# A change to a kernel

A Trainium2 kernel in raw Bass. Each change is traced through the code before it is run; then its result is given, and at the end why.

## The inputs

From the reference program:

~~~python
D_MODEL = 1024
BATCH = 1
SEQ = 512
DEPTH = 2
N_MIXERS = 2
N_ATTN_LAYERS = (DEPTH + 1) // 2
N_RWKV_LAYERS = DEPTH // 2
HEAD_DIM = 64
N_HEADS = D_MODEL // HEAD_DIM
N_META = 16
BLOCK = 128
D_FF = ((-(-8 * D_MODEL // 3)) + 255) // 256 * 256
DECAY_LORA = max(32, int(round(1.8 * D_MODEL ** 0.5 / 32)) * 32)
AAA_LORA = max(32, int(round(1.8 * D_MODEL ** 0.5 / 32)) * 32)
MV_LORA = max(32, int(round(1.3 * D_MODEL ** 0.5 / 32)) * 32)
GATE_LORA = max(32, int(round(0.6 * D_MODEL ** 0.8 / 32)) * 32)
RMS_EPS = 1e-6
GN_EPS = 64e-5
L2_EPS = 1e-12
kernel_name = 'hybrid_stickbreak_rwkv7_block'
_drawn_inputs = setup_inputs
def setup_inputs(seed: int = 0) -> dict:
    key = jax.random.key(seed)
    ks = jax.random.split(key, 32)
    D, H, N, F = D_MODEL, N_HEADS, HEAD_DIM, D_FF
    NA, NR = N_ATTN_LAYERS, N_RWKV_LAYERS
    def nrm(k, shape, scale):
        return jax.random.normal(k, shape, jnp.float32) * scale
    return {
        'x': nrm(ks[0], (BATCH, SEQ, D), 1.0),
        'meta_tokens': nrm(ks[1], (N_META, D), 1.0),
        'attn_norm': 1.0 + nrm(ks[2], (NA, D), 0.05),
        'w_qkv': nrm(ks[3], (NA, D, 3 * D), D ** -0.5),
        'w_o_attn': nrm(ks[4], (NA, D, D), D ** -0.5),
        'rwkv_norm': 1.0 + nrm(ks[5], (NR, D), 0.05),
        'rwkv_mu': jax.random.uniform(ks[6], (NR, 6, D), jnp.float32),
        'w_rkv': nrm(ks[7], (NR, 3, D, D), D ** -0.5),
        'w_o_rwkv': nrm(ks[8], (NR, D, D), D ** -0.5),
        'w0': jax.random.uniform(ks[9], (NR, D), jnp.float32, minval=-6.5, maxval=-1.5),
        'w1': nrm(ks[10], (NR, D, DECAY_LORA), D ** -0.5),
        'w2': nrm(ks[11], (NR, DECAY_LORA, D), DECAY_LORA ** -0.5),
        'a0': nrm(ks[12], (NR, D), 0.1),
        'a1': nrm(ks[13], (NR, D, AAA_LORA), D ** -0.5),
        'a2': nrm(ks[14], (NR, AAA_LORA, D), AAA_LORA ** -0.5),
        'v0': 1.0 + nrm(ks[15], (NR, D), 0.1),
        'v1': nrm(ks[16], (NR, D, MV_LORA), D ** -0.5),
        'v2': nrm(ks[17], (NR, MV_LORA, D), MV_LORA ** -0.5),
        'g1': nrm(ks[18], (NR, D, GATE_LORA), D ** -0.5),
        'g2': nrm(ks[19], (NR, GATE_LORA, D), GATE_LORA ** -0.5),
        'k_k': 0.85 + nrm(ks[20], (NR, D), 0.05),
        'k_a': 1.0 + nrm(ks[21], (NR, D), 0.05),
        'r_k': nrm(ks[22], (NR, H, N), 0.1),
        'ln_x_w': 1.0 + nrm(ks[23], (NR, D), 0.05),
        'ln_x_b': nrm(ks[24], (NR, D), 0.01),
        'ffn_norm': 1.0 + nrm(ks[25], (DEPTH, D), 0.05),
        'w_ffn_in': nrm(ks[26], (DEPTH, D, 2 * F), D ** -0.5),
        'w_ffn_out': nrm(ks[27], (DEPTH, F, D), F ** -0.5),
        'final_norm': 1.0 + nrm(ks[28], (D,), 0.05),
    }
def setup_inputs(seed=0):
    import zlib
    import numpy as np
    out = dict(_drawn_inputs(seed))
    spreads = {}
    factors = {'w1': 2.951,
     'w2': 2.902,
     'a0': 3.776,
     'v0': 72.452,
     'k_k': 2.712,
     'ln_x_w': 2.853,
     'ln_x_b': 8.0,
     'v1': 2.739,
     'v2': 2.753}
    for name, (base, spread) in spreads.items():
        noise = np.random.default_rng([zlib.crc32(name.encode()), seed]).standard_normal(out[name].shape)
        drawn = base * np.exp(spread * noise) if base else spread * noise
        out[name] = jnp.asarray(drawn.astype(out[name].dtype))
    for name, factor in factors.items():
        out[name] = (out[name] * factor).astype(out[name].dtype)
    return out
~~~

## The kernel

This version passes the check below. Parts that the changes do not touch are left out, as marked.

~~~python
import math
import concourse.bass as bass
from concourse import mybir
from concourse.alu_op_type import AluOpType as ALU
from contextlib import ExitStack
F32 = mybir.dt.float32
F32R = mybir.dt.float32r
ACT = mybir.ActivationFunctionType
ds = bass.ds
P = 128
D = 1024
T = 528
META = 16
SEQ = T - META
KT = D // P
HALF = T // 2
# ... lines 17 to 24 left out
GROUPS = SEQ // P
C = 64
# ... lines 27 to 34 left out
INPUTS = ['x', 'meta_tokens', 'attn_norm', 'w_qkv', 'w_o_attn', 'rwkv_norm', 'rwkv_mu', 'w_rkv', 'w_o_rwkv',
          'w0', 'w1', 'w2', 'a0', 'a1', 'a2', 'v0', 'v1', 'v2', 'g1', 'g2', 'k_k', 'k_a', 'r_k', 'ln_x_w', 'ln_x_b',
          'ffn_norm', 'w_ffn_in', 'w_ffn_out', 'final_norm']
VECTORS = [('attn_norm', 0), ('rwkv_norm', 0), ('mu', 0), ('mu', 1), ('mu', 2), ('mu', 3), ('mu', 4), ('mu', 5),
# ... lines 39 to 46 left out
def flat(ap):
    return ap.rearrange("p a b -> p (a b)")
def setup(nc, d, ctx):
# ... lines 50 to 56 left out
    k.res = k.sb("res", [P, KT, T])
# ... lines 58 to 64 left out
    k.ident = k.sb("ident", [P, P])
    k.ones = k.sb("ones", [P, P])
    k.vec = k.sb("vec", [P, len(VECTORS), KT])
    k.rstd = k.sb("rstd", [P, T])
    k.eps = k.sb("eps", [P, 3])
    k.psg = ctx.enter_context(nc.psum_tensor("psg", [P, 4, 512], F32))
    k.psx = ctx.enter_context(nc.psum_tensor("psx", [P, 4, 512], F32))
# ... lines 72 to 79 left out
    k.x_hi, k.x_lo = (k.sb(n, [P, KT, T], F32R) for n in ("x_hi", "x_lo"))
# ... lines 81 to 84 left out
def vcol(k, name, which=0):
    n = VECTORS.index((name, which))
    return lambda m: k.vec[:, n, ds(m, 1)]
def load_unit(k, sp, j, src, kt):
    rows, _, cols = src.shape
    sp.dma_start(k.raw[j][0:rows, 0:kt, 0:cols], src).then_inc(k.raw_loaded[j].h, 16)
# ... lines 91 to 95 left out
class Gemm:
    def __init__(self, src, kt, bodies, fresh=False):
        self.src, self.kt, self.bodies = src, kt, bodies
        self.fresh = fresh
def gemm_sync(k, sp, g, nxt):
    def load_body(i, at, stage):
        for j in range(2):
            sp.wait_ge(k.lo_ready[j].h, k.bodies + i + 1)
            load_unit(k, sp, j, stage.src(at, j), stage.kt)
# ... lines 105 to 109 left out
def halves(k, j):
    return k.psg[:, 2 * j:2 * j + 2, 0:k.half]
def begin_at(k, t0):
    k.t0, k.half = t0, (T - t0) // 2
def as_halves(ap):
    return ap.rearrange("p o (a b) -> p (o a) b", a=2)
def live(k, ap, m):
    return as_halves(ap[:, ds(m, 1), k.t0:T])
PIECES = [(0, 0, 512, 0, META), (1, 0, 400, 1, 128), (1, 400, 32, 0, 0), (2, 0, 272, 2, 256), (2, 272, 144, 3, 384),
          (2, 416, 16, 4, 512)]
BANK_AT = [0, 512, 944]
SCORES = 1376
# ... lines 122 to 127 stand in the diff
    return slice(BANK_AT[bank] + col + skip, BANK_AT[bank] + col + width)
class Attention:
    def __init__(self, k, d, nxt):
        self.k, self.d, self.nxt = k, d, nxt
# ... lines 132 to 143 stand in the diff
        k = self.k
        b = State()
        area = Area(k.nc, k.high_base, SBUF_END)
        b.o_hi, b.o_lo = (area.tile(f"o_{n}", [P, KT, T], F32R) for n in ("hi", "lo"))
        b.o_end = area.at
        b.tok = area.tile("tok", [P, 5, D])
        b.rows = area.tile("rows", [P, 2, P])
        b.sq = [area.tile(f"x_sq{q}", [P, T]) for q in range(2)]
        b.acc = area.tile("x_acc", [P, T])
# ... lines 153 to 158 left out
        b.att = b.rest
        self.b = b
        return b
    def banks(self, i):
        k = self.k
        if i == 0:
            return k.psg[:, 0, 0:HALF], k.psg[:, 1, 0:HALF]
        return k.psg[:, 3, 0:HALF], k.psx[:, 3, 0:HALF]
    def scores(self, hp, which):
# ... lines 168 to 190 stand in the diff
        sp.wait_ge(self.v_saved.h, 16 * PAIRS)
    def scalar(self, act):
        k, d, b, nc = self.k, self.d, self.b, self.k.nc
        gain = vcol(k, 'attn_norm')
        for n, (name, which) in enumerate(VECTORS):
            src = d['rwkv_mu'][0] if name == 'mu' else d[name]
            if name == 'final_norm':
                src = src.rearrange("(a f) -> a f", a=1)
            if name == 'r_k':
# ... lines 200 to 210 stand in the diff
            if m >= 2:
                act.wait_ge(self.acc_r.h, m - 1)
            nc.scalar.activation(b.sq[m % 2][:], k.res[:, m, :], ACT.Square).then_inc(self.sq_r.h, 1)
        unit_hi(k, act, 2, KT)
        act.wait_ge(self.sum_d.h, 1)
        nc.scalar.activation(k.rstd[:].rearrange("p (a b) -> p a b", a=2), k.psx[:, 0:2, 0:HALF], ACT.Ln, scale=1.0 / D,
                             bias=k.eps[:, 0:1]).then_inc(self.rs_r.h, 1)
        act.wait_ge(self.rs_r.h, 1)
        nc.scalar.activation(k.rstd[:], k.rstd[:], ACT.Exp, scale=-0.5).then_inc(self.rs_r.h, 1)
        def exponent(p, hp, which):
            n = 4 * p + 2 * hp + which
            act.wait_ge(self.clip_r.h, n + 1)
            part = self.part(b.rest[hp], which)
            nc.scalar.activation(part, part, ACT.Exp).then_inc(self.exp_r.h, 1)
        def logarithm(p, hp, which):
            n = 4 * p + 2 * hp + which
            act.wait_ge(self.exp_r.h, n + 1)
            part = self.part(b.rest[hp], which)
            nc.scalar.activation(part, part, ACT.Ln, bias=k.eps[:, 1:2]).then_inc(self.ln_r.h, 1)
        def rest_high(p, hp, which):
            n = 4 * p + 2 * hp + which
# ... lines 232 to 234 left out
            nc.scalar.activation(self.part(b.rest_hi[hp], which), self.part(b.rest[hp], which), ACT.Copy)\
                .then_inc(self.rhi_r.h, 1)
        def attend(p, hp):
            act.wait_ge(self.later_d.h, 2 * p + hp + 1)
            for which in range(2):
                nc.scalar.activation(self.part(b.att[hp], which), self.scores(hp, which), ACT.Exp).then_inc(self.att_r.h, 1)
        for p in range(PAIRS):
# ... lines 242 to 258 left out
            if not last:
                unit_hi(k, act, 3 * p + 5, KT)
            act.wait_ge(self.out_d.h, p + 1)
            nc.scalar.activation(b.o_hi[:, p, META:T], k.psg[:, 0, :], ACT.Copy)
            nc.scalar.activation(b.o_hi[:, p, 0:META], k.psg[:, 1, 0:META], ACT.Copy).then_inc(self.ohi_r.h, 1)
    def part(self, t, which):
        banks, width, cols = NEAR[which]
        return t[:, cols].rearrange("p (a b) -> p a b", b=width)
# ... lines 267 to 278 stand in the diff
                                           ALU.subtract).then_inc(self.xl_r.h, 1)
        def evict(i, c):
            cols = slice(c * HALF, c * HALF + HALF)
            ps = self.banks(i)[c]
            if c == 0:
                dve.wait_ge(self.half_d.h, i + 1)
            else:
                dve.wait_ge(k.unit_done[i % 2].h, i // 2 + 1)
            freed = self.half_r if c == 0 else k.psum_free[i % 2]
            p, which = i // 3, i % 3
            if which == 0:
                nc.vector.scalar_tensor_tensor(b.q[:, cols], ps, HD ** -0.5, k.rstd[:, cols], ALU.mult,
                                               ALU.mult).then_inc(freed.h, 1)
            elif which == 1:
# ... lines 293 to 297 left out
        def clip(p, hp, which):
            if which == 0:
                dve.wait_ge(self.z_d.h, 2 * p + hp + 1)
            if p and which == 0:
                dve.wait_ge(self.out_d.h, p)
            nc.vector.tensor_scalar(self.part(b.rest[hp], which), self.scores(hp, which), EXP_MAX, None,
                                    ALU.min).then_inc(self.clip_r.h, 1)
        def softplus(p, hp, which):
            dve.wait_ge(self.ln_r.h, 4 * p + 2 * hp + which + 1)
            part = self.part(b.rest[hp], which)
            nc.vector.tensor_tensor(part, part, self.scores(hp, which), ALU.max).then_inc(self.rest_r.h, 1)
        def rest_low(p, hp):
            n = 4 * p + 2 * hp + 1
# ... lines 311 to 327 stand in the diff
        evict(0, 1)
        evict(1, 0)
        evict(1, 1)
        for p in range(PAIRS):
            last = p == PAIRS - 1
            unit_lo(k, dve, 3 * p + 3, KT)
            clip(p, 0, 0)
            clip(p, 0, 1)
# ... lines 336 to 351 left out
            nc.vector.tensor_copy(b.vtok[:, 0:4, :], k.psx[:, 0, :].rearrange("p (g f) -> p g f", g=4))
            nc.vector.tensor_copy(b.vtok[0:META, 4, :], k.psx[0:META, 1, 0:P]).then_inc(self.vt_r.h, 1)
# ... lines 354 to 357 left out
            nc.vector.tensor_tensor(b.o_lo[:, p, 0:META], k.psg[:, 1, 0:META], b.o_hi[:, p, 0:META].bitcast(F32), ALU.subtract)
            nc.vector.tensor_tensor(b.o_lo[:, p, META:T], k.psg[:, 0, :], b.o_hi[:, p, META:T].bitcast(F32),
# ... lines 360 to 362 left out
    def gpsimd(self, pool):
# ... lines 364 to 366 left out
        nc.gpsimd.memset(k.ident[:], 0.0).then_inc(self.const_r.h, 1)
        nc.gpsimd.memset(k.ones[:], 1.0).then_inc(self.const_r.h, 1)
        nc.gpsimd.memset(k.eps[:, 0:1], RMS_EPS).then_inc(self.const_r.h, 1)
        nc.gpsimd.memset(k.eps[:, 1:2], 1.0).then_inc(self.const_r.h, 1)
        nc.gpsimd.memset(k.eps[:, 2:3], GN_EPS).then_inc(self.const_r.h, 1)
        pool.wait_ge(self.const_r.h, 5)
        nc.gpsimd.affine_select(out=k.ident[:], in_=k.ident[:], compare_op=ALU.not_equal, fill=1.0, base=0,
                                pattern=[[-1, P]], channel_multiplier=1).then_inc(self.const_r.h, 1)
        nc.gpsimd.memset(b.work[0][:], 0.0).then_inc(self.made_r.h, 1)
        nc.gpsimd.memset(b.work[1][:], -1.0).then_inc(self.made_r.h, 1)
        nc.gpsimd.memset(b.work[2][:], -1.0).then_inc(self.made_r.h, 1)
        nc.gpsimd.memset(b.vtok[:, 4, :], 0.0).then_inc(self.made_r.h, 1)
        nc.gpsimd.memset(b.kk[:, T:5 * P], 0.0).then_inc(self.made_r.h, 1)
        pool.wait_ge(self.made_r.h, 5)
        nc.gpsimd.affine_select(out=b.work[0][:], in_=b.work[0][:], compare_op=ALU.is_gt, fill=MASKED, base=0,
                                pattern=[[1, P]], channel_multiplier=-1).then_inc(self.made_r.h, 1)
        nc.gpsimd.affine_select(out=b.work[1][:], in_=b.work[1][:], compare_op=ALU.is_ge, fill=0.0, base=0,
                                pattern=[[-1, P]], channel_multiplier=1).then_inc(self.made_r.h, 1)
        pool.wait_ge(self.made_r.h, 7)
        pool.wait_ge(self.const_r.h, 6)
        nc.gpsimd.tensor_copy(b.neg[:], b.work[0][:])
        nc.gpsimd.tensor_copy(b.tri[:], b.work[1][:])
        nc.gpsimd.tensor_copy(b.minus[:], b.work[2][:])
# ... lines 390 to 396 stand in the diff
        for p in range(PAIRS):
            for hp in range(2):
                n = 4 * p + 2 * hp
                pool.wait_ge(self.rhi_r.h, n + 1)
                nc.gpsimd.tensor_tensor(self.part(b.rest_lo[hp], 0), self.part(b.rest[hp], 0),
# ... lines 402 to 416 stand in the diff
            hi, lo = k.x_hi[:, t, c * HALF:c * HALF + HALF], k.x_lo[:, t, c * HALF:c * HALF + HALF]
            for n, (w, x) in enumerate(((k.w_hi[j], hi), (k.w_hi[j], lo), (k.w_lo[j], hi))):
                done = mm(out, w[:, t, :], x, start=t == 0 and n == 0, stop=t == KT - 1 and n == 2)
            if t == KT - 1:
                done.then_inc(self.half_d.h if c == 0 else k.unit_done[j].h, 1)
        def half(i, c):
            if c == 0:
                pe.wait_ge(k.lo_ready[i % 2].h, i // 2 + 1)
# ... lines 425 to 429 left out
        def z(p):
# ... lines 431 to 435 left out
            for bank, col, width, key, t0 in PIECES:
                for hp, ps in enumerate((k.psg, k.psx)):
                    rows = slice(HD * hp, HD * hp + HD)
                    mm(ps[:, bank, col:col + width], b.kk[rows, key * P:key * P + P], b.q[rows, t0:t0 + width],
                       start=col == 0, stop=True, skip_group_check=True)
            for hp, ps in enumerate((k.psg, k.psx)):
                for bank, col, width, key, t0 in PIECES:
                    skip = t0 - key * P
                    size = min(width, P - skip)
                    done = mm(ps[:, bank, col:col + size], b.ident_r[:], b.neg[:, skip:skip + size], start=False, stop=True,
                              skip_group_check=True)
                done.then_inc(self.z_d.h, 1)
        def later(p, hp):
            ps = (k.psg, k.psx)[hp]
            pe.wait_ge(self.rlo_near.h, 2 * p + hp + 1)
            pe.wait_ge(self.rlo_far.h, 2 * p + hp + 1)
            for a, (bank, col, width, key, t0) in enumerate(PIECES):
                for r in (b.rest_hi[hp], b.rest_lo[hp]):
                    mm(ps[:, bank, col:col + width], b.tri[:], r[:, piece_cols(a)], start=False, stop=True,
                       skip_group_check=True)
            for a, (bank, col, width, key, t0) in enumerate(PIECES):
                for c, (_, _, width2, key2, t2) in enumerate(PIECES):
                    if key2 > key and a != 2:
                        at = col + t2 - t0
                        for r in (b.rest_hi[hp], b.rest_lo[hp]):
                            done = mm(ps[:, bank, at:at + width2], b.minus[:], r[:, piece_cols(c)], start=False, stop=True,
                                      skip_group_check=True)
            done.then_inc(self.later_d.h, 1)
        def turn_v(p):
            self.wait_freed(pe, 3 * p + 2)
            pe.wait_ge(self.att_r.h, 4 * p + 4)
            for g in range(5):
                size = P if g < 4 else META
                out = k.psx[:, 0, g * P:g * P + P] if g < 4 else k.psx[0:META, 1, 0:P]
                done = nc.tensor.transpose(out, b.v[:, g * P:g * P + size], k.ident[:])
            done.then_inc(self.vt_d.h, 1)
        def values(p):
            pe.wait_ge(self.vt_r.h, p + 1)
            for a, (bank, col, width, key, t0) in enumerate(PIECES):
                for hp in range(2):
                    rows = slice(HD * hp, HD * hp + HD)
                    if a != 2:
                        mm(k.psg[rows, 0, t0 - META:SEQ], b.vtok[:, key, rows], b.att[hp][:, piece_cols(a)], start=a == 0,
                           stop=a == 5, skip_group_check=True)
            for hp in range(2):
                rows = slice(HD * hp, HD * hp + HD)
                at = piece_cols(2).start
                done = mm(k.psg[rows, 1, 0:META], b.vtok[:, 0, rows], b.att[hp][:, at:at + META], start=True, stop=True,
# ... lines 484 to 496 stand in the diff
            if t < KT:
# ... lines 498 to 516 stand in the diff
            half(3 * p + 2, 0)
            half(3 * p + 2, 1)
            if fill:
                half(3 * p + 3, 0)
            later(p, 0)
            later(p, 1)
            if fill:
                half(3 * p + 3, 1)
            turn_v(p)
# ... lines 526 to 551 left out
def columns(w, rows, at):
    r0, n = rows
    view = w[r0 * P:(r0 + n) * P, :].rearrange("(t p) c -> p t c", p=P)
    return lambda i, j: view[:, :, ds(at(i, j) * P, P)]
# ... lines 556 to 559 left out
        out.append(Gemm(columns(w_in, (0, KT), lambda i, j, half=half: j * FT + half * FHALF + i), KT, FHALF,
                        fresh=fresh and half == 0))
        out.append(Gemm(columns(w_out, (half * FHALF, FHALF), lambda i, j: 2 * i + j), FHALF, KT // 2))
    return out
def unit_load(k, sp, u, src, kt):
    j = u % 2
    sp.wait_ge(k.lo_ready[j].h, u // 2)
    load_unit(k, sp, j, src, kt)
# ... lines 568 to 576 left out
def unit_products(k, pe, u, rows, spans, x_hi, x_lo, first, last):
    j = u % 2
    for c, (at, size) in enumerate(spans):
        for t in rows:
            hi, lo = x_hi[:, t, at:at + size], x_lo[:, t, at:at + size]
            for n, (w, x) in enumerate(((k.w_hi[j], hi), (k.w_hi[j], lo), (k.w_lo[j], hi))):
                done = k.nc.tensor.matmul(k.psg[:, 2 * j + c, 0:size], w[:, t, :], x,
                                          start=t == first and n == 0, stop=t == last and n == 2)
    return done
MLP_UNITS = KT + 2 * (2 * FHALF + KT)
class Mlp:
    def __init__(self, k, n, wo, stages, nxt):
        self.k, self.n, self.nxt, self.tail = k, n, nxt, n == 1
        self.u0 = 2 * k.bodies
        self.spans = [(0, HALF), (HALF, HALF)] if n == 0 else [(META, SEQ)]
        self.t0 = self.spans[0][0]
        self.size = self.spans[0][1]
        self.gain = vcol(k, 'ffn_norm', n)
        self.srcs = [(wo.src(m // 2, m % 2), KT) for m in range(KT)]
        for half in range(2):
            g_in, g_out = stages[2 * half], stages[2 * half + 1]
            self.srcs += [(g_in.src(r, j), KT) for r in range(FHALF) for j in range(2)]
            self.srcs += [(g_out.src(m // 2, m % 2), FHALF) for m in range(KT)]
        if nxt is not None:
            self.srcs += [(nxt.src(0, j), nxt.kt) for j in range(2)]
        self.units = MLP_UNITS
        if self.tail:
            self.turned, self.copied, self.diag_r, self.left_r, self.right_r = (
                k.sem("t_" + x) for x in ("turned", "copied", "diag", "left", "right"))
        else:
            self.half_d, self.half_r = k.sem("half_done"), k.sem("half_added")
        names = ("sq", "sums_in", "x_hi", "x_lo", "sum", "rs", "sig", "act", "prod", "mid_hi", "mid_lo")
        (self.sq_r, self.acc_r, self.xh_r, self.xl_r, self.sum_r, self.rs_r, self.sg_r, self.p_r,
         self.prod_r, self.mh_r, self.ml_r) = (k.sem(f"m{n}_" + x) for x in names)
    def cols(self, t):
        return t[:, self.t0:T].rearrange("p (a b) -> p a b", b=self.size)
    def psum(self, j):
        return self.k.psg[:, 2 * j:2 * j + len(self.spans), 0:self.size]
# ... lines 615 to 628 left out
    def sync(self, sp):
        for i in range(2, len(self.srcs)):
            src, kt = self.srcs[i]
            unit_load(self.k, sp, self.u0 + i, src, kt)
# ... lines 633 to 638 left out
    def scalar(self, act, b):
        k, nc = self.k, self.k.nc
        nc.scalar.preload_act_table_set("natural_log_exp_and_others")
        for m in range(KT):
            self.hi(act, m + 2)
            self.wait_freed(act, m)
            nc.scalar.activation(b.x_hi[:, m, self.t0:T], k.res[:, m, self.t0:T], ACT.Copy,
                                 scale=self.gain(m)).then_inc(self.xh_r.h, 1)
            if m >= 2:
                act.wait_ge(self.acc_r.h, m - 1)
            nc.scalar.activation(b.sq[m % 2][:, self.t0:T], k.res[:, m, self.t0:T], ACT.Square).then_inc(self.sq_r.h, 1)
        act.wait_ge(self.sum_r.h, 1)
        nc.scalar.activation(self.cols(k.rstd), k.psx[:, 0:len(self.spans), 0:self.size], ACT.Ln, scale=1.0 / D,
# ... lines 652 to 654 left out
        for half in range(2):
# ... lines 656 to 667 left out
            elif half == 1:
# ... lines 669 to 672 left out
    def vector(self, dve, b):
        k, nc = self.k, self.k.nc
        def accumulate(m):
            dve.wait_ge(self.sq_r.h, m + 1)
            if m == 1:
                nc.vector.tensor_tensor(b.acc[:, self.t0:T], b.sq[0][:, self.t0:T], b.sq[1][:, self.t0:T],
                                        ALU.add).then_inc(self.acc_r.h, 2)
            elif m > 1:
                dve.wait_ge(self.acc_r.h, m)
                nc.vector.tensor_tensor(b.acc[:, self.t0:T], b.acc[:, self.t0:T], b.sq[m % 2][:, self.t0:T],
                                        ALU.add).then_inc(self.acc_r.h, 1)
        def accumulate_tail(m):
            dve.wait_ge(self.sq_r.h, KT + m + 1)
            if m == 1:
                nc.vector.tensor_tensor(b.acc[:, self.t0:T], b.sq[0][:, self.t0:T], b.sq[1][:, self.t0:T],
                                        ALU.add).then_inc(self.acc_r.h, 2)
            elif m > 1:
                dve.wait_ge(self.acc_r.h, KT + m)
                nc.vector.tensor_tensor(b.acc[:, self.t0:T], b.acc[:, self.t0:T], b.sq[m % 2][:, self.t0:T],
                                        ALU.add).then_inc(self.acc_r.h, 1)
        def low(m):
            dve.wait_ge(self.xh_r.h, m + 1)
            nc.vector.scalar_tensor_tensor(b.x_lo[:, m, self.t0:T], k.res[:, m, self.t0:T], self.gain(m),
                                           b.x_hi[:, m, self.t0:T].bitcast(F32), ALU.mult,
                                           ALU.subtract).then_inc(self.xl_r.h, 1)
        def residual(i, m):
            self.wait_done(dve, i)
            row = self.cols(k.res[:, m, :])
            nc.vector.tensor_tensor(row, row, self.psum(i % 2), ALU.add).then_inc(self.freed(i), 1)
        def residual_halves(i, m):
            dve.wait_ge(self.half_d.h, 1)
            row = k.res[:, m, :]
            nc.vector.tensor_tensor(row[:, 0:HALF], row[:, 0:HALF], k.psg[:, 2 * (i % 2), 0:HALF], ALU.add)\
                .then_inc(self.half_r.h, 1)
            self.wait_done(dve, i)
            nc.vector.tensor_tensor(row[:, HALF:T], row[:, HALF:T], k.psg[:, 2 * (i % 2) + 1, 0:HALF], ALU.add)\
# ... lines 709 to 753 left out
        if self.tail:
            dve.wait_ge(self.rs_r.h, 4)
            for g in range(GROUPS):
                if g == 0:
                    dve.wait_ge(self.copied.h, GROUPS)
                nc.vector.tensor_scalar(b.tok[:, g, 0:D // 2], b.tok[:, g, 0:D // 2], b.rs4[:, g:g + 1], None,
                                        ALU.mult).then_inc(self.left_r.h, 1)
            nc.vector.tensor_scalar(b.tok[:, GROUPS - 1, D // 2:D], k.psx[:, GROUPS - 1, :], b.rs4[:, GROUPS - 1:GROUPS],
                                    None, ALU.mult).then_inc(self.left_r.h, 1)
    def tail_scalar(self, act, b):
        k, nc = self.k, self.k.nc
        nc.scalar.preload_act_table_set("natural_log_exp_and_others")
        for m in range(KT):
# ... lines 767 to 769 left out
            if m >= 2:
                act.wait_ge(self.acc_r.h, KT + m - 1)
            nc.scalar.activation(b.sq[m % 2][:, self.t0:T], k.res[:, m, self.t0:T], ACT.Square).then_inc(self.sq_r.h, 1)
            if m == 4:
                act.wait_ge(self.turned.h, 1)
                for g in range(GROUPS):
                    nc.scalar.activation(b.tok[:, g, 0:D // 2], k.psx[:, g, :], ACT.Copy).then_inc(self.copied.h, 1)
        act.wait_ge(self.sum_r.h, 2)
        nc.scalar.activation(b.rs4[:], k.psg[:, 1, 0:2 * GROUPS].rearrange("p (g o) -> p g o", o=2)[:, :, 0], ACT.Ln,
                             scale=1.0 / D, bias=k.eps[:, 0:1]).then_inc(self.rs_r.h, 1)
# ... lines 780 to 782 left out
        act.wait_ge(self.turned.h, 2)
        for g in range(GROUPS - 1):
            nc.scalar.activation(b.tok[:, g, D // 2:D], k.psx[:, g, :], ACT.Copy, scale=b.rs4[:, g:g + 1])\
                .then_inc(self.right_r.h, 1)
    def next_norm(self, act, b):
        k, nc = self.k, self.k.nc
        nc.scalar.preload_act_table_set("natural_log_exp_and_others")
        for m in range(KT):
            i = self.out_unit(1, m)
            self.hi(act, i + 2)
            if m >= 2:
                act.wait_ge(self.acc_r.h, KT + m - 1)
            if m < KT - 1:
                self.wait_freed(act, i)
                nc.scalar.activation(b.sq[m % 2][:], k.res[:, m, :], ACT.Square).then_inc(self.sq_r.h, 1)
        row, last = k.res[:, KT - 1, :], b.sq[(KT - 1) % 2]
        act.wait_ge(self.half_r.h, 1)
        nc.scalar.activation(last[:, 0:HALF], row[:, 0:HALF], ACT.Square).then_inc(self.sq_r.h, 1)
        self.wait_freed(act, self.out_unit(1, KT - 1))
        nc.scalar.activation(last[:, HALF:T], row[:, HALF:T], ACT.Square).then_inc(self.sq_r.h, 1)
# ... lines 803 to 807 left out
    def next_sums(self, pe, b):
        k = self.k
        pe.wait_ge(self.acc_r.h, 2 * KT - 1)
        last = b.sq[(KT - 1) % 2]
        for c, (at, size) in enumerate(self.spans):
            k.nc.tensor.matmul(k.psx[:, c, 0:size], k.ones[:], b.acc[:, at:at + size], start=True, stop=False)
        for c, (at, size) in enumerate(self.spans):
            pe.wait_ge(self.sq_r.h, 2 * KT + c)
            done = k.nc.tensor.matmul(k.psx[:, c, 0:size], k.ones[:], last[:, at:at + size], start=False, stop=True)
        done.then_inc(self.sum_r.h, 1)
    def tail_turn(self, pe, b, m):
# ... lines 819 to 822 left out
        if m == KT // 2:
            pe.wait_ge(self.copied.h, GROUPS)
# ... lines 825 to 829 left out
        if q == KT // 2 - 1:
            done.then_inc(self.turned.h, 1)
    def tail_sums(self, pe, b):
        k = self.k
        pe.wait_ge(self.acc_r.h, 2 * KT - 1)
# ... lines 835 to 838 left out
        pe.wait_ge(self.sq_r.h, 2 * KT)
# ... lines 840 to 844 left out
    def tail_sync(self, sp, b, out):
        view = out[0].rearrange("(g p) f -> g p f", p=P)
        for g in range(GROUPS):
            sp.wait_ge(self.left_r.h, g + 1)
            sp.dma_start(view[g][:, 0:D // 2], b.tok[:, g, 0:D // 2]).then_inc(self.k.stored.h, 16)
            if g < GROUPS - 1:
                sp.wait_ge(self.right_r.h, g + 1)
            else:
                sp.wait_ge(self.left_r.h, GROUPS + 1)
            sp.dma_start(view[g][:, D // 2:D], b.tok[:, g, D // 2:D]).then_inc(self.k.stored.h, 16)
        sp.wait_ge(self.k.stored.h, self.k.stored.n + 16 * 2 * GROUPS)
    def gpsimd(self, pool, b):
        nc = self.k.nc
        if self.tail:
            gain = vcol(self.k, 'final_norm')
            for m in range(KT):
                nc.gpsimd.tensor_scalar(b.diag[:, m, :], self.k.ident[:], gain(m), None, ALU.mult).then_inc(self.diag_r.h, 1)
# ... lines 862 to 867 left out
    def tensor(self, pe, b):
# ... lines 869 to 874 left out
        def products(i, rows, x_hi, x_lo, count, spans=None):
# ... lines 876 to 879 left out
        for half in range(2):
            for i in range(self.gate_unit(half, 0), self.out_unit(half, 0)):
                u = begin(i)
                if i == KT:
# ... lines 884 to 893 left out
                    pe.wait_ge(self.acc_r.h, KT)
# ... lines 895 to 898 left out
                else:
                    products(i, range(KT), b.x_hi, b.x_lo, KT).then_inc(k.unit_done[u % 2].h, 1)
# ... lines 901 to 927 left out
        k, (at, size) = self.k, self.spans[c]
# ... lines 929 to 969 left out
    b.x_hi, b.x_lo = k.x_hi, k.x_lo
    b.mid_hi, b.mid_lo = (sb(f"mid_{p}", [P, FHALF, T], F32R) for p in ("hi", "lo"))
    b.gate, b.sig, b.up, b.acc = (sb(n, [P, T]) for n in ("gate", "sig", "up", "acc"))
    b.sq = [sb(f"row_sq{q}", [P, T]) for q in range(2)]
    Mlp(k, 0, wo, stages, nxt).run(b)
def mlp_last(k, wo, stages, out, base, free):
    def at(name, shape, offset, dt=F32):
# ... lines 977 to 980 left out
    b.x_hi, b.x_lo = at("x3_hi", [P, KT, T], 0, F32R), at("x3_lo", [P, KT, T], arr, F32R)
    b.mid_hi, b.mid_lo = (at(f"mid1_{p}", [P, FHALF, T], 2 * arr + q * mid, F32R) for q, p in enumerate(("hi", "lo")))
    b.gate, b.sig, b.up, b.acc, sq0, sq1 = (at(f"{n}_1", [P, T], 2 * arr + 2 * mid + q * row)
                                            for q, n in enumerate(("gate", "sig", "up", "acc", "row_sq0", "row_sq1")))
    b.sq = [sq0, sq1]
# ... lines 986 to 988 left out
    b.tok = late.tile("tok_out", [P, GROUPS, D])
# ... lines 990 to 1005 left out
    for n, (first, second, rank) in LORA.items():
# ... lines 1007 to 1012 left out
    for n, which in (('r', 0), ('k', 1), ('v_big', 2)):
# ... lines 1014 to 1020 left out
class Area:
    def __init__(self, nc, at, end):
        self.nc, self.at, self.end = nc, at, end
    def tile(self, name, shape, dt=F32):
        size = 4
        for n in shape[1:]:
            size *= n
        at = -(-self.at // 32) * 32
        assert at + size <= self.end, name
        self.at = at + size
# ... lines 1031 to 1038 left out
class Front:
# ... lines 1040 to 1045 left out
        for first, second, name in ((V1, V2, 'v'), (W1, W2, 'w'), (A1, A2, 'a')):
# ... lines 1047 to 1059 left out
    def src(self, i, j):
# ... lines 1061 to 1083 left out
    def part(self, act, n):
        m = n % KT
        if n < KT:
            if n == 0:
                act.wait_ge(self.const_r.h, 1)
# ... lines 1089 to 1110 left out
    def sync(self, sp):
        k, r = self.k, self.r
        sp.wait_ge(self.rs_r.h, 1)
        sp.dma_start(k.res_kept, k.res[:]).then_inc(self.spilled.h, 16)
# ... lines 1115 to 1123 left out
    def scalar(self, act):
        k, r, nc = self.k, self.r, self.k.nc
        def second(which, out, bias):
            for m in range(KT):
                if m < KT - 1:
                    act.wait_ge(self.turn_d.h, (KT - 1) * which + m + 1)
                else:
                    self.wait_done(act, (V2, W2, A2)[which])
# ... lines 1132 to 1148 left out
        def square(m):
# ... lines 1150 to 1152 left out
            nc.scalar.activation(r.sq[m % 2][:].rearrange("p (a b) -> p a b", a=2), real(r.kk_in, m), ACT.Square,
                                 scale=vcol(k, 'k_k')(m)).then_inc(self.sq_r.h, 1)
# ... lines 1155 to 1409 left out
    def gpsimd(self, pool):
        k, r, nc = self.k, self.r, self.k.nc
        n = VECTORS.index(('k_a', 0))
        at = VECTORS.index(('mu', 0))
        nc.gpsimd.tensor_scalar(r.omu[:], k.vec[:, at:at + 6, :], -1.0, 1.0, ALU.mult, ALU.add).then_inc(self.const_r.h, 1)
# ... lines 1415 to 1447 left out
    def tensor(self, pe):
# ... lines 1449 to 1455 left out
        def row_products(i, n, c):
            j, t = (self.u0 + i) % 2, n % KT
            hi, lo = self.dest(n)
            at, size = spans[c]
# ... lines 1460 to 1469 left out
        def unit_by_rows(i, first):
            begin(i)
            for t in range(KT):
                self.wait_low(pe, first + t)
                for c in range(2):
                    row_products(i, first + t, c)
        def second(i, rank, which):
# ... lines 1477 to 1480 left out
            for m in range(KT):
# ... lines 1482 to 1489 left out
                done.then_inc(self.turn_d.h if m < KT - 1 else k.unit_done[j].h, 1)
        def head_sums(*ms):
            for m in ms:
                pe.wait_ge(self.sq_r.h, m + 1)
# ... lines 1494 to 1564 left out
def chunk_masks(k, ch, pool):
# ... lines 1566 to 1572 left out
    for hp in range(2):
        rows = slice(C * hp, C * hp + C)
# ... lines 1575 to 1579 left out
        for e, mask in enumerate(ch.cross):
            w = 2 ** (e + 1)
            view = mask[rows, :].rearrange("p (g w) -> p g w", w=w)
            steps.append((view, ALU.is_ge, 0.0, 0, [[-2 * w, C // (2 * w)], [0, w]], 1))
            steps.append((view, ALU.is_ge, 0.0, w - 1, [[2 * w, C // (2 * w)], [0, w]], -1))
        for view, op, fill, base, pattern, by in steps:
# ... lines 1586 to 1595 left out
def chunk_stage(k, r):
    nc = k.nc
    with ExitStack() as tmp:
# ... lines 1599 to 1613 left out
        turned = [k.raw[n // 2][:, (n % 2) * half_unit:(n % 2 + 1) * half_unit, :].rearrange("p a (b c) -> p (a b) c", c=C)
# ... lines 1615 to 1652 left out
        with nc.Block() as block:
            @block.sync
            def _(sp):
                sp.dma_start(k.res[:], k.res_kept).then_inc(res_in.h, 16)
# ... lines 1657 to 1728 left out
            def _(dve):
# ... lines 1730 to 1781 left out
                def masks(mask):
# ... lines 1783 to 1790 left out
                def reads(n, p, half):
                    nc.vector.tensor_tensor(arm[p][:].rearrange("p (b m) c -> p b m c", b=2)[:, :, pairs(half), :],
                                            quad_ps[:, :, :, C:2 * C], masks(ch.incl[:]), ALU.mult).then_inc(arm_r.h, 1)
# ... lines 1794 to 1834 left out
                dve.wait_ge(zero_r.h, len(turned) + 1)
                steps(dve, step)
            @block.tensor
            def _(pe):
                mm = nc.tensor.matmul
# ... lines 1840 to 1873 left out
                def quads(n, p, half, parts=(0, 1)):
# ... lines 1875 to 1878 left out
                    first = half * KT + parts[0] * KT // 2
# ... lines 1880 to 2017 left out
def rwkv_arrays(k):
# ... lines 2019 to 2035 left out
    r.sq = [area.tile(f"kk_sq{q}", [P, T]) for q in range(2)]
# ... lines 2037 to 2041 left out
    rows = k.res[:].rearrange("p a b -> p (a b)")
# ... lines 2043 to 2048 left out
def output_stage(k, g, nxt, r, g_hid):
# ... lines 2050 to 2052 left out
    prod, cent, sq, rs = ([r.gs[:, 2 * n + q, 0:SEQ] for q in range(2)] for n in range(4))
# ... lines 2054 to 2058 left out
    prod_r, cent_r, sq_r, var_r, rs_r, bon_r, y_r, fin_r, sums, hid_in, hid_h, hid_l, gate_d = (
        k.sem("o_" + n) for n in ("prod", "cent", "sq", "var", "rs", "bonus", "y", "fin", "sums", "hid_in", "hid_hi",
                                  "hid_lo", "gate_done"))
    area = Area(nc, r.free, SBUF_END)
    with nc.Block() as block:
# ... lines 2064 to 2072 left out
        def _(act):
# ... lines 2074 to 2079 left out
            def high(m):
                act.wait_ge(fin_r.h, m + 1)
                nc.scalar.activation(k.x_hi[:, m, META:T], fin[m % 2], ACT.Copy).then_inc(k.xh_ready.h, 1)
            for m in range(KT):
                q = m % 2
                act.wait_ge(cent_r.h, m + 1)
                nc.scalar.activation(sq[q], cent[q], ACT.Square).then_inc(sq_r.h, 1)
# ... lines 2087 to 2101 left out
        def _(dve):
# ... lines 2103 to 2122 left out
            for m in range(KT):
# ... lines 2124 to 2126 left out
                dve.wait_ge(sums.h, m + 1)
# ... lines 2128 to 2145 left out
        def _(pe):
# ... lines 2147 to 2149 left out
            def head_sums(m):
# ... lines 2151 to 2155 left out
                nc.tensor.matmul(ps[q][:, BONUS, :], r.heads[:], prod[q], start=True, stop=True).then_inc(sums.h, 1)
            head_sums(0)
            for m in range(KT):
# ... lines 2159 to 2168 left out
                pe.wait_ge(sq_r.h, m + 1)
                nc.tensor.matmul(ps[q][:, VAR, :], r.heads[:], sq[q], start=True, stop=True).then_inc(var_r.h, 1)
# ... lines 2171 to 2193 left out
~~~

## The check

Each version is built for the chip and then run in the instruction-level simulator with its race detector on. The run must end, and the outputs must be finite and agree with the reference within bounds. A version can fail by a data race, a semaphore race, a deadlock, NaN or inf, wrong values, a read of memory that it has not written, or a refusal by the build. The simulator fills memory that was never written with NaN and refuses most reads of bytes that still belong to an earlier tile. The race detector takes semaphore waits and drains, with what follows from them, as order. Queue order serves between TensorE's matmuls and transposes, except in the row-tile case below; on another engine it does not order a compute instruction's write after an earlier compute instruction's read, whatever the distance. It also counts as data races, when nothing orders them, two engines on one PSUM bank and 32-partition quadrant, reads included; two matmuls from different row tiles of one tiling mode into one bank and quadrant; and two Pool instructions in which different Q7 cores both read or both write the same 16 partitions, the cores being counted from each operand's start partition. A wait on an engine's compute instruction covers its earlier compute instructions. Most reads of SBUF or PSUM bytes last written under another tensor's name are refused, padding included.

## Change 1, to the kernel above

~~~diff
--- before.py
+++ after.py
@@ -122,6 +122,7 @@
 NEAR = [(slice(0, 1), 512, slice(0, 512)), (slice(1, 3), 432, slice(512, SCORES))]
 EXP_MAX = 40.0
 PAIRS = H // 2
+ROWS_AHEAD = 3
 ATT_UNITS = 3 * PAIRS
 def piece_cols(n, skip=0):
     bank, col, width, _, _ = PIECES[n]
@@ -132,12 +133,14 @@
         view = d['w_qkv'][0].rearrange("(t p) c -> p t c", p=P)
         self.srcs = [view[:, :, (KT * which + p) * P:(KT * which + p + 1) * P] for p in range(PAIRS) for which in range(3)]
         self.srcs += [nxt.src(0, j) for j in range(2)]
-        (self.const_r, self.made_r, self.x_in, self.vec_in, self.vec_d, self.vec_r, self.turn_d, self.res_r, self.xh_r,
+        (self.const_r, self.made_r, self.meta_in, self.x_in, self.gain_in, self.vec_in, self.gain_d, self.gain_r, self.meta_d,
+         self.meta_r, self.vec_d, self.vec_r, self.turn_d, self.res_r, self.xh_r,
          self.xl_r, self.sq_r, self.acc_r, self.sum_d, self.rs_r, self.half_d, self.half_r, self.z_d, self.clip_r,
          self.exp_r, self.ln_r, self.rest_r, self.rhi_r, self.rlo_near, self.rlo_far, self.later_d, self.att_r, self.vt_d,
          self.vt_r, self.out_d, self.ohi_r, self.olo_r, self.v_saved) = (
             k.sem("a_" + n) for n in (
-                "const", "masks", "x_in", "vec_in", "vec_turned", "vec", "turned", "res", "x_hi", "x_lo", "sq", "sums",
+                "const", "masks", "meta_in", "x_in", "gain_in", "vec_in", "gain_turned", "gain", "meta_turned", "meta", "vec_turned",
+                "vec", "turned", "res", "x_hi", "x_lo", "sq", "sums",
                 "sum", "rstd", "half", "half_read", "z", "clipped", "exp", "ln", "rest", "rest_hi", "lo_near", "lo_far",
                 "later", "att", "v_turned", "v_tok", "out", "o_hi", "o_lo", "v_saved"))
     def memory(self):
@@ -168,23 +171,22 @@
         banks, width, _ = NEAR[which]
         return (self.k.psg, self.k.psx)[hp][:, banks, 0:width]
     def turned(self, m):
-        k = self.k
-        if m % 2 == 0:
-            return k.psx[:, 0, :], k.psx[:, 1, :]
-        return k.psx[:, 2, :], k.psg[:, 2, :]
+        return self.k.psx[:, m % ROWS_AHEAD, :]
     def wait_freed(self, eng, i):
         eng.wait_ge(self.k.psum_free[i % 2].h, i // 2 + 2)
     def sync(self, sp):
         k, d, b = self.k, self.d, self.b
-        sp.dma_start(b.tok[0:META, 0, :], d['meta_tokens']).then_inc(self.x_in.h, 16)
+        sp.dma_start(b.tok[0:META, 0, :], d['meta_tokens']).then_inc(self.meta_in.h, 16)
         view = d['x'][0].rearrange("(g p) f -> p g f", p=P)
-        sp.dma_start(b.tok[:, 1:5, :], view).then_inc(self.x_in.h, 16)
+        sp.dma_start(b.tok[:, 1:5, 0:D // 2], view[:, :, 0:D // 2]).then_inc(self.x_in.h, 16)
         for i in range(ATT_UNITS + 2):
             if i >= 6 and i % 3 == 0:
                 p = i // 3 - 2
                 self.wait_freed(sp, 3 * p + 2)
                 sp.dma_start(k.v_first[:, p, :], b.v[:]).then_inc(self.v_saved.h, 16)
             unit_load(k, sp, i, self.srcs[i], KT)
+            if i == 0:
+                sp.dma_start(b.tok[:, 1:5, D // 2:D], view[:, :, D // 2:D]).then_inc(self.x_in.h, 16)
         p = PAIRS - 1
         self.wait_freed(sp, 3 * p + 2)
         sp.dma_start(k.v_first[:, p, :], b.v[:]).then_inc(self.v_saved.h, 16)
@@ -200,11 +202,13 @@
                 src = src.rearrange("a h n -> a (h n)")
             r = n * KT
             act.dma_start(b.rows[r % P:r % P + KT, r // P, :],
-                          src[which:which + 1, :].rearrange("a (m p) -> (a m) p", p=P)).then_inc(self.vec_in.h, 16)
+                          src[which:which + 1, :].rearrange("a (m p) -> (a m) p", p=P))\
+                .then_inc(self.vec_in.h if n else self.gain_in.h, 16)
         nc.scalar.preload_act_table_set("natural_log_exp_and_others")
         unit_hi(k, act, 0, KT)
         unit_hi(k, act, 1, KT)
-        act.wait_ge(self.vec_r.h, 1)
+        act.wait_ge(self.gain_r.h, 1)
+        act.wait_ge(self.meta_r.h, 1)
         for m in range(KT):
             act.wait_ge(self.res_r.h, m + 1)
             nc.scalar.activation(k.x_hi[:, m, :], k.res[:, m, :], ACT.Copy, scale=gain(m)).then_inc(self.xh_r.h, 1)
@@ -267,12 +271,9 @@
     def vector(self, dve):
         k, b, nc = self.k, self.b, self.k.nc
         gain = vcol(k, 'attn_norm')
-        cut = META + 3 * P
         def copied(m):
             dve.wait_ge(self.turn_d.h, m + 1)
-            left, right = self.turned(m)
-            nc.vector.tensor_copy(k.res[:, m, 0:cut], left[:, 0:cut])
-            nc.vector.tensor_copy(k.res[:, m, cut:T], right[:, 0:P]).then_inc(self.res_r.h, 1)
+            nc.vector.tensor_copy(k.res[:, m, META:T], self.turned(m)).then_inc(self.res_r.h, 1)
         def low(m):
             dve.wait_ge(self.xh_r.h, m + 1)
             nc.vector.scalar_tensor_tensor(k.x_lo[:, m, :], k.res[:, m, :], gain(m), k.x_hi[:, m, :].bitcast(F32), ALU.mult,
@@ -311,17 +312,22 @@
             dve.wait_ge(self.rhi_r.h, n + 1)
             nc.vector.tensor_tensor(self.part(b.rest_lo[hp], 1), self.part(b.rest[hp], 1),
                                     self.part(b.rest_hi[hp], 1).bitcast(F32), ALU.subtract).then_inc(self.rlo_far.h, 1)
-        dve.wait_ge(self.vec_d.h, 1)
-        nc.vector.tensor_copy(flat(k.vec[:]), k.psg[:, 3, 0:len(VECTORS) * KT]).then_inc(self.vec_r.h, 1)
-        copied(0)
-        copied(1)
+        dve.wait_ge(self.gain_d.h, 1)
+        nc.vector.tensor_copy(k.vec[:, 0, :], k.psg[:, 3, 0:KT]).then_inc(self.gain_r.h, 1)
+        dve.wait_ge(self.meta_d.h, 1)
+        nc.vector.tensor_copy(k.res[:, :, 0:META], k.psg[:, 2, 0:P].rearrange("p (m t) -> p m t", t=META))\
+            .then_inc(self.meta_r.h, 1)
+        for m in range(ROWS_AHEAD):
+            copied(m)
         unit_lo(k, dve, 0, KT)
         for m in range(KT):
             low(m)
-            if m + 2 < KT:
-                copied(m + 2)
+            if m + ROWS_AHEAD < KT:
+                copied(m + ROWS_AHEAD)
             if m == 0:
                 unit_lo(k, dve, 1, KT)
+        dve.wait_ge(self.vec_d.h, 1)
+        nc.vector.tensor_copy(flat(k.vec[:])[:, KT:], k.psg[:, 2, P + KT:P + len(VECTORS) * KT]).then_inc(self.vec_r.h, 1)
         unit_lo(k, dve, 2, KT)
         dve.wait_ge(self.rs_r.h, 2)
         evict(0, 0)
@@ -390,7 +396,7 @@
         nc.gpsimd.tensor_copy(b.ident_r[:], k.ident[:]).then_inc(self.made_r.h, 1)
         pool.wait_ge(self.sq_r.h, 2)
         nc.gpsimd.tensor_tensor(b.acc[:], b.sq[0][:], b.sq[1][:], ALU.add).then_inc(self.acc_r.h, 2)
-        for m in range(2, KT):
+        for m in range(2, KT - 1):
             pool.wait_ge(self.sq_r.h, m + 1)
             pool.wait_ge(self.acc_r.h, m)
             nc.gpsimd.tensor_tensor(b.acc[:], b.acc[:], b.sq[m % 2][:], ALU.add).then_inc(self.acc_r.h, 1)
@@ -402,15 +408,16 @@
                                         self.part(b.rest_hi[hp], 0).bitcast(F32), ALU.subtract).then_inc(self.rlo_near.h, 1)
     def tensor(self, pe):
         k, b, nc = self.k, self.b, self.k.nc
-        groups = [(0, META, 0)] + [(META + P * g, P, g + 1) for g in range(4)]
         mm = nc.tensor.matmul
         def turn(m):
-            if m >= 2:
-                pe.wait_ge(self.res_r.h, m - 1)
-            left, right = self.turned(m)
-            for at, size, g in groups:
-                out = right[:, 0:P] if g == 4 else left[:, at:at + size]
-                done = nc.tensor.transpose(out, b.tok[0:size, g, m * P:m * P + P], k.ident[0:size, 0:size])
+            if m == 0:
+                pe.wait_ge(self.x_in.h, 16)
+            elif m == KT // 2:
+                pe.wait_ge(self.x_in.h, 2 * 16)
+            if m >= ROWS_AHEAD:
+                pe.wait_ge(self.res_r.h, m - ROWS_AHEAD + 1)
+            for g in range(GROUPS):
+                done = nc.tensor.transpose(self.turned(m)[:, g * P:g * P + P], b.tok[:, g + 1, m * P:m * P + P], k.ident[:])
             done.then_inc(self.turn_d.h, 1)
         def products(i, t, c):
             j, out = i % 2, self.banks(i)[c]
@@ -484,13 +491,15 @@
                           skip_group_check=True)
             done.then_inc(self.out_d.h, 1)
         pe.wait_ge(self.const_r.h, 6)
-        pe.wait_ge(self.vec_in.h, 16 * len(VECTORS))
-        left = len(VECTORS) * KT - P
-        nc.tensor.transpose(k.psg[:, 3, 0:P], b.rows[:, 0, :], k.ident[:])
-        nc.tensor.transpose(k.psg[:, 3, P:P + left], b.rows[0:left, 1, :], k.ident[0:left, 0:left]).then_inc(self.vec_d.h, 1)
-        pe.wait_ge(self.x_in.h, 16 * 2)
-        turn(0)
-        turn(1)
+        pe.wait_ge(self.meta_in.h, 16)
+        for m in range(KT):
+            done = nc.tensor.transpose(k.psg[:, 2, m * META:m * META + META], b.tok[0:META, 0, m * P:m * P + P],
+                                       k.ident[0:META, 0:META])
+        done.then_inc(self.meta_d.h, 1)
+        pe.wait_ge(self.gain_in.h, 16)
+        nc.tensor.transpose(k.psg[:, 3, 0:KT], b.rows[0:KT, 0, :], k.ident[0:KT, 0:KT]).then_inc(self.gain_d.h, 1)
+        for m in range(ROWS_AHEAD):
+            turn(m)
         lag = 2
         pe.wait_ge(k.lo_ready[0].h, 1)
         for t in range(KT + lag):
@@ -498,19 +507,29 @@
                 pe.wait_ge(self.xl_r.h, t + 1)
                 products(0, t, 0)
                 products(0, t, 1)
-                if t + 2 < KT:
-                    turn(t + 2)
+                if t + ROWS_AHEAD < KT:
+                    turn(t + ROWS_AHEAD)
             if t == lag:
                 pe.wait_ge(k.lo_ready[1].h, 1)
-                pe.wait_ge(self.vec_r.h, 1)
+                pe.wait_ge(self.gain_r.h, 1)
             if t >= lag:
                 products(1, t - lag, 0)
                 products(1, t - lag, 1)
             if t == KT:
-                pe.wait_ge(self.acc_r.h, KT)
+                pe.wait_ge(self.acc_r.h, KT - 1)
                 for c in range(2):
-                    done = mm(k.psx[:, c, 0:HALF], k.ones[:], b.acc[:, c * HALF:c * HALF + HALF], start=True, stop=True)
+                    mm(k.psx[:, c, 0:HALF], k.ones[:], b.acc[:, c * HALF:c * HALF + HALF], start=True, stop=False)
+                pe.wait_ge(self.sq_r.h, KT)
+                for c in range(2):
+                    done = mm(k.psx[:, c, 0:HALF], k.ones[:], b.sq[(KT - 1) % 2][:, c * HALF:c * HALF + HALF], start=False,
+                              stop=True)
                 done.then_inc(self.sum_d.h, 1)
+        pe.wait_ge(self.vec_in.h, 16 * (len(VECTORS) - 1))
+        pe.wait_ge(self.meta_r.h, 1)
+        left = len(VECTORS) * KT - P
+        nc.tensor.transpose(k.psg[:, 2, P:2 * P], b.rows[:, 0, :], k.ident[:])
+        nc.tensor.transpose(k.psg[:, 2, 2 * P:2 * P + left], b.rows[0:left, 1, :], k.ident[0:left, 0:left])\
+            .then_inc(self.vec_d.h, 1)
         for p in range(PAIRS):
             fill = p < PAIRS - 1
             z(p)
~~~

### Trace

1. Hunks in order.
 - A constant `ROWS_AHEAD = 3`.
 - New semaphores `meta_in`, `gain_in`, `gain_d`, `gain_r`, `meta_d`, `meta_r`, with 8 more string names to match.
 - `turned(m)` becomes one psx bank, `m % 3`.
 - SP: meta tokens go to `meta_in`. The x load is split into two column halves, both on `x_in`, the second issued after unit load 0.
 - ACT: row DMA n=0 signals `gain_in`, the others `vec_in`. Waits on `gain_r` and `meta_r` replace `vec_r`.
 - DVE: `copied` writes `res[:, m, META:T]`. Separate copies serve the gain (psg bank 3), meta (psg bank 2, columns 0:128) and, after the low loop, the other vectors (psg bank 2).
 - Pool: the sum loop stops at m=6.
 - PE: `turn` has x waits. Meta and gain transposes come first, the last square goes through a second pair of sum matmuls, and the vector transposes come after the t loop.

2. Names. The tuple gains meta_in, gain_in, gain_d, gain_r, meta_d, meta_r. The strings gain "meta_in", "gain_in", "gain_turned", "gain", "meta_turned", "meta". In tuple order, `meta_in, x_in, gain_in, vec_in, gain_d, gain_r, meta_d, meta_r, vec_d, vec_r` face `meta_in, x_in, gain_in, vec_in, gain_turned, gain, meta_turned, meta, vec_turned, vec`. That is six new on each side, so step 1's count of 8 strings was wrong. The unpack matches.

3. x loading. SP issues `b.tok[:, 1:5, 0:D // 2]` with `x_in` += 16. At i=0, `unit_load` waits `lo_ready[0] >= 0`, which holds at once, and issues the weight DMA on `raw_loaded[0]`. Then `b.tok[:, 1:5, D // 2:D]` is issued with `x_in` += 16. No printed wait on `x_in` separates the two x DMAs, so both are in flight together.

4. Can PE's `pe.wait_ge(self.x_in.h, 16)` at m=0 be met by the wrong increments? The Trainium skill's DMA page says a DMA's increment arrives as separate +1 writes per engine, that completion is not FIFO per issuing engine, and that two in-flight DMAs on one semaphore can satisfy the first's threshold before the first has landed. Here 10 engine completions of the first half and 6 of the second give 16. The second half's 16 alone would also do. Then `turn(0)` transposes `b.tok[:, 1, 0:128]` while the first half may still be writing. Does an earlier PE wait help? The preceding waits are const_r, meta_in and gain_in; none concerns x. At m=4, `2 * 16` is the full total and is sound. The m=0..2 reads rest on the ambiguous wait. The old code waited only for 32, the total of both transfers on `x_in`. This suspicion stays open as a fault.

5. Vector and meta loads. `meta_in` carries one DMA and is waited at 16. `gain_in` carries one. `vec_in` carries len-1 DMAs and is waited at `16 * (len(VECTORS) - 1)`, the total. These waits are unambiguous.

6. Psx rotation. turn(0..2) write psx 0, 1, 2. turn(3) at t=0 writes bank 0 after `res_r >= 1`, so copied(0) is done. turn(7) writes bank 1 after `res_r >= 5`, covering copied(4). Psx 3 belongs to `banks(1)[1]` and is no longer used by turning. Bank use is ordered.

7. Gain and meta banks. Meta transposes fill psg bank 2 columns 0..127 (8 x 16). DVE reads them as (m t) into `res[:, :, 0:16]`, matching the order. Gain is in psg bank 3 columns 0:8. `products(1, ...)` writes psg bank 3 only after PE's `gain_r >= 1`. ACT waits `gain_r` and `meta_r` before m=0. DVE's `low` reads the gain and meta columns after `xh_r`, which follows both. Closed.

8. Sums. Pool reaches acc_r = 2 + 5 = 7 after m=6, and PE waits `KT - 1` = 7. For ACT at m=7, `acc_r >= 6` means m=5's use of sq[1] is over. Could the first sum matmul hit psx bank 1 while copied(7) reads it? PE at t=7 already waited `xl_r >= 8`, which follows `xh_r` 8 and `res_r` 8. Then `sq_r >= 8` covers sq[1], and start=False adds to the same bank just started. The result is the sum of eight squares.

9. Late vectors. PE waits `meta_r` before writing psg bank 2 columns 128:256 and 256:256+left. The number of vectors is partly left out; the named inputs give 19, so left=24. DVE reads 136..280, which is 144 columns, into `flat(vec)[:, 8:152]`. Column P + r holds vector row r, correctly. Any overlay of `b.rows` lies in lines left out. The DVE writes `evict`, `clip` and beyond come after DVE's own `vec_d` wait, which covers the transposes' reads. The opening of `z` is left out, though DVE's vector read precedes its evictions.

10. Deadlock. DVE waits `vec_d` before `unit_lo(2)`. PE reaches the vector transposes needing only units 0 and 1, the low rows, `acc_r` 7 and `sq_r` 8. `unit_hi(2)` on ACT comes after its squares. Turn(3)'s own wait needs only copied(0), and `lo_ready[1]` follows low(0) and copied(3). No cycle appears.

11. Weighing. The one fault is the wait at 16 on `x_in`, with two unordered DMAs raising the same semaphore. It holds statically on every schedule, since nothing orders the second increment after the wait. It could also surface as a race on `tok`, but its root is a wait that different increments can meet, and PE reaches that wait at its first turn. A checker that detects such waits should report a semaphore race first; the values themselves might well come out right.

Verdict before the run: it fails with a semaphore race (chance of passing: 9 in 100).

### Result

The version failed with a semaphore race.

~~~text
SemaphoreRace: PE (I-1071) waits for semaphore $117 a_x_in >= 16, which can be met by SP (I-77) (incremented it to 16) and also by SP (I-80) (incremented it to 32): on hardware the wait may pass after either.
~~~

## Trying a fix

Steps 4 and 11 found it: the wait for 16 on `a_x_in` can be met by I-77's increment to 16 or I-80's to 32, the two x halves. Each half needs its own semaphore; sharing `gain_d` between both early PE completions keeps the total unchanged.

~~~diff
--- before.py
+++ after.py
@@ -134,5 +134,5 @@
         self.srcs = [view[:, :, (KT * which + p) * P:(KT * which + p + 1) * P] for p in range(PAIRS) for which in range(3)]
         self.srcs += [nxt.src(0, j) for j in range(2)]
-        (self.const_r, self.made_r, self.meta_in, self.x_in, self.gain_in, self.vec_in, self.gain_d, self.gain_r, self.meta_d,
+        (self.const_r, self.made_r, self.meta_in, self.x_in, self.x_right, self.gain_in, self.vec_in, self.gain_d, self.gain_r,
          self.meta_r, self.vec_d, self.vec_r, self.turn_d, self.res_r, self.xh_r,
          self.xl_r, self.sq_r, self.acc_r, self.sum_d, self.rs_r, self.half_d, self.half_r, self.z_d, self.clip_r,
@@ -140,5 +140,5 @@
          self.vt_r, self.out_d, self.ohi_r, self.olo_r, self.v_saved) = (
             k.sem("a_" + n) for n in (
-                "const", "masks", "meta_in", "x_in", "gain_in", "vec_in", "gain_turned", "gain", "meta_turned", "meta", "vec_turned",
+                "const", "masks", "meta_in", "x_in", "x_right", "gain_in", "vec_in", "gain_turned", "gain", "meta", "vec_turned",
                 "vec", "turned", "res", "x_hi", "x_lo", "sq", "sums",
                 "sum", "rstd", "half", "half_read", "z", "clipped", "exp", "ln", "rest", "rest_hi", "lo_near", "lo_far",
@@ -187,5 +187,5 @@
             unit_load(k, sp, i, self.srcs[i], KT)
             if i == 0:
-                sp.dma_start(b.tok[:, 1:5, D // 2:D], view[:, :, D // 2:D]).then_inc(self.x_in.h, 16)
+                sp.dma_start(b.tok[:, 1:5, D // 2:D], view[:, :, D // 2:D]).then_inc(self.x_right.h, 16)
         p = PAIRS - 1
         self.wait_freed(sp, 3 * p + 2)
@@ -313,7 +313,6 @@
             nc.vector.tensor_tensor(self.part(b.rest_lo[hp], 1), self.part(b.rest[hp], 1),
                                     self.part(b.rest_hi[hp], 1).bitcast(F32), ALU.subtract).then_inc(self.rlo_far.h, 1)
-        dve.wait_ge(self.gain_d.h, 1)
+        dve.wait_ge(self.gain_d.h, 2)
         nc.vector.tensor_copy(k.vec[:, 0, :], k.psg[:, 3, 0:KT]).then_inc(self.gain_r.h, 1)
-        dve.wait_ge(self.meta_d.h, 1)
         nc.vector.tensor_copy(k.res[:, :, 0:META], k.psg[:, 2, 0:P].rearrange("p (m t) -> p m t", t=META))\
             .then_inc(self.meta_r.h, 1)
@@ -414,5 +413,5 @@
                 pe.wait_ge(self.x_in.h, 16)
             elif m == KT // 2:
-                pe.wait_ge(self.x_in.h, 2 * 16)
+                pe.wait_ge(self.x_right.h, 16)
             if m >= ROWS_AHEAD:
                 pe.wait_ge(self.res_r.h, m - ROWS_AHEAD + 1)
@@ -496,5 +495,5 @@
             done = nc.tensor.transpose(k.psg[:, 2, m * META:m * META + META], b.tok[0:META, 0, m * P:m * P + P],
                                        k.ident[0:META, 0:META])
-        done.then_inc(self.meta_d.h, 1)
+        done.then_inc(self.gain_d.h, 1)
         pe.wait_ge(self.gain_in.h, 16)
         nc.tensor.transpose(k.psg[:, 3, 0:KT], b.rows[0:KT, 0, :], k.ident[0:KT, 0:KT]).then_inc(self.gain_d.h, 1)
~~~

`x_in` and `x_right` each receive one DMA's 16, so each PE wait has a single source. `meta_d` is gone, which holds the semaphore total level. PE raises `gain_d` to 1 after the meta transposes and to 2 after the gain transpose, and DVE waits for 2 before both copies, so no cycle arises. What remains is a second race that the first message hid, perhaps through left-out overlays; the printed bank order speaks against one. Chance of passing: 88 in 100.

The patched version passed the check.

The run confirms that `x_in` and `x_right` with one DMA each remove the ambiguous wait; the patched version was not run on a chip. The patch cures the fault and keeps the split x load. Sharing `gain_d` gives up no printed overlap: PE already did the meta transposes before the gain transpose, and DVE copied the gain first. No run tested that merge alone.

## Why change 1 failed

The rule comes from the message and from the Trainium skill's DMA page: up to 16 engines post +1 each, completion is not FIFO per issuing engine, and two DMAs in flight on one semaphore can fill a threshold before the first has landed.

The earlier kernel waited for `16 * 2`, the whole total of its two DMAs, so every increment was needed.

A chip is exposed too: the transposes of rows 0 to 2 could read `tok` before the first half lands. The DMA page settles the hazard; wrong values on a chip are not run.

The trace in hindsight. Step 4 decided it, and its cause matches the message.

Step 1: "8 more string names" is false; six are added, as step 2 corrects.

Step 6: psx bank 3 "is no longer used by turning" is false in what it implies; the old `turned` used psx 0, 1, 2 and psg 2, so it never used psx 3.

Step 10: "needing only units 0 and 1, the low rows, `acc_r` 7 and `sq_r` 8" is false; PE also waits on `x_in`, `res_r`, `gain_r`, `meta_r` and `vec_in` before those transposes.

Step 9 rested on left-out lines for what may overlay `b.rows` and for the start of `z`. The patched version keeps the sums and the vector transposes of change 1 as they were, so its pass supports steps 8 and 9 there.

To carry over. When one DMA is split into two so that a reader can start on the first part, check whether the early wait sits below the sum of increments that can be in flight on its semaphore. A partial threshold does not identify which of two unordered DMAs has landed. It is sound where the increment that it does not count is ordered after the wait, or after the increments that it counts.
